# A change to a kernel

A Trainium2 kernel in raw Bass. Each change is traced through the code before it is run; then its result is given, and at the end why.

## The inputs

From the reference program:

~~~python
D_MODEL = 1024
BATCH = 1
SEQ = 256
DEPTH = 2
PLE_DIM = 256
N_MIXERS = 2
D_FF = 2816
FFN_HALF = 0.5
MLA_HEADS = 16
MLA_Q_RANK = 512
MLA_KV_RANK = 256
MLA_NOPE = 64
MLA_ROPE = 32
MLA_V = 64
ROPE_THETA = 10000.0
FOX_HEADS = 16
FOX_HEAD_DIM = 64
Q_BLOCK = 128
EPS = 1e-6
N_MLA_LAYERS = (DEPTH + N_MIXERS - 1) // N_MIXERS
N_FOX_LAYERS = DEPTH // N_MIXERS
DEPTH_2 = 1
BRANCH_W = D_MODEL // 2
POOL_WINDOWS = (2, 4, 8, 16)
N_POOL_GROUPS = len(POOL_WINDOWS)
POOL_GROUP_W = BRANCH_W // N_POOL_GROUPS
DILATED_GROUPS = ((128, 1), (512, 4), (2048, 16))
N_ATT_GROUPS = len(DILATED_GROUPS)
HEAD_DIM = 64
HEADS_PER_GROUP = BRANCH_W // HEAD_DIM
N_ATT_HEADS = N_ATT_GROUPS * HEADS_PER_GROUP
QKV_W = N_ATT_HEADS * HEAD_DIM
NUM_BUCKETS = 32
MAX_DISTANCE = 1024
IN_W = 2 * BRANCH_W + 3 * QKV_W + BRANCH_W + 2 * D_MODEL
RMS_EPS = 1e-6
NEG_INF = -1e30
_drawn_inputs = setup_inputs
def setup_inputs(seed=0):
    out = dict(first_inputs(seed))
    for name, value in second_inputs(seed + 1).items():
        if name != "x":
            out[name + "_2"] = value
    return out
def setup_inputs(seed=0):
    import zlib
    import numpy as np
    out = dict(_drawn_inputs(seed))
    spreads = {}
    factors = {'mla_g_q_lat': 3.292,
     'mla_g_qn': 3.404,
     'mla_g_kn': 3.43,
     'fox_g_qn': 3.068,
     'fox_g_kn': 2.706,
     'norm_gain_2': 3.971,
     'b_gate_2': 28.701,
     'rel_bias_2': 4.641,
     'pool_scale_2': 3.137}
    for name, (base, spread) in spreads.items():
        noise = np.random.default_rng([zlib.crc32(name.encode()), seed]).standard_normal(out[name].shape)
        drawn = base * np.exp(spread * noise) if base else spread * noise
        out[name] = __import__('jax').numpy.asarray(drawn.astype(out[name].dtype))
    for name, factor in factors.items():
        out[name] = (out[name] * factor).astype(out[name].dtype)
    return out
~~~

## The kernel

This version passes the check below. Parts that the changes do not touch are left out, as marked.

~~~python
from contextlib import ExitStack
import numpy as np
import concourse.bass as bass
from concourse import mybir
F32 = mybir.dt.float32
F32R = mybir.dt.float32r
BF16 = mybir.dt.bfloat16
I32 = mybir.dt.int32
ALU = mybir.AluOpType
ACT = mybir.ActivationFunctionType
AX = mybir.AxisListType.X
P = 128
S = 256
NT = S // P
D = 1024
DK = D // P
# ... lines 17 to 19 left out
H = 16
QR, KVR, ROPE, NOPE = 512, 256, 32, 64
DQ = NOPE + ROPE
LAT = QR + KVR + ROPE
HD = 64
# ... lines 25 to 27 left out
RING = 4
GC = 2048
NEG = -1.0e30
# ... lines 31 to 37 left out
B2_FILL = [0, 1, 2, 3, 4, 5, 6, 7, 8, 9, 10, 12, 14, 16, 17, 19]
B2_POOL, B2_MIX, B2_YAT, B2_YBT, B2_PA, B2_PB, B2_OUT = 11, 13, 15, 18, 20, 22, 24
B2_QKV = [(1, 2, 3), (4, 5, 6), (7, 8, 9)]
RES, RUN = 4, 64
UNITS = [(0, n) for n in range(4)] + [(1, n) for n in range(2)] + [(2, n) for n in range(2)]
NU = len(UNITS)
U_FILLS = (2 * NU, 2 * NU, 2 * NU, NU)
# ... lines 45 to 49 left out
def plan():
    sizes = {
        "norm": (0, 0, (1, 1, 1, 1), (4, 4, 4, 4)),
        "ffn": (33, 13, (6, 5, 0, 0), (6, 5, 0, 0)),
# ... lines 54 to 62 stand in the diff
             ("fox", "fox"), ("n6", "norm"), ("f3", "ffn_p"), ("n7", "norm"), ("p1", "ple"), ("n8", "norm"),
             ("b2", "b2")]
    g = q = 0
    f, r = [0] * 4, [0] * 4
    at = {}
    for name, kind in order:
        at[name] = (g, q, tuple(f), tuple(r))
# ... lines 70 to 72 left out
        r = [a + b for a, b in zip(r, dr)]
# ... lines 74 to 80 stand in the diff
S_FILL = 10
OT_READS = tuple(HEADS["mla"][1][b] + H for b in range(4))
OT_FILLS = tuple(HEADS["mla"][0][b] + (H // 2, H // 2, H, H)[b] for b in range(4))
# ... lines 84 to 101 stand in the diff
            return ctx.enter_context(nc.semaphore(name))
        top = [0]
        def sb(name, shape, dt=F32):
            n = int(np.prod(shape[1:])) * (2 if dt == BF16 else 4)
            t = nc.alloc_sbuf_tensor_at(name, list(shape), dt, offset=BASE + top[0])
            top[0] += (n + 31) // 32 * 32
            return t
        BASE = (nc.sbuf_base + 63) // 64 * 64
        raw = sb("raw", [P, RING, GC])
        wh = sb("wh", [P, RING, GC], F32R)
        wl = sb("wl", [P, RING, GC], F32R)
        h = sb("h", [P, NT, D])
        hn = sb("hn", [P, NT, D])
        x_at = top[0]
        xh = sb("xh", [P, DK, S], F32R)
        xl = sb("xl", [P, DK, S], F32R)
        ident = sb("ident", [P, P])
# ... lines 119 to 124 stand in the diff
        tab = sb("tab", [P, 2, NT, 4, 16])
        ssq = sb("ssq", [P, NT])
        rstd = sb("rstd", [P, NT])
        rstdp = sb("rstdp", [P, NT])
# ... lines 129 to 134 left out
        nmx = sb("nmx", [P, NT, NH2])
        rs = sb("rs", [P, NT, NH2])
        rin = sb("rin", [P, NT, NH2])
        bf = sb("bf", [P, H])
        mxp = sb("mxp", [P, 2, NT])
        fl = sb("fl", [P, 3, NT, H])
# ... lines 141 to 143 left out
            def x(name, shape, dt=F32, offset=None):
                n = int(np.prod(shape[1:])) * (2 if dt == BF16 else 4)
                o = at[0] if offset is None else offset
                at[0] = max(at[0], o + (n + 31) // 32 * 32)
                return nc.alloc_sbuf_tensor_at(name, list(shape), dt, offset=XB + o)
# ... lines 149 to 190 left out
        x = region()
# ... lines 192 to 206 stand in the diff
        zl = x("zl", [P, DK, S], F32R)
        gts = x("gts", [P, NT, 2 * D])
        o_g = (2 * 3 * NT * 512 + 2 * DK * S) * 4
        bands = x("bands", [P, 2, 4, S], offset=o_g)
        u = x("u", [P, NT, 512], offset=o_g + 8 * 1024)
        plT = x("plT", [P, 4, S], offset=o_g + 12 * 1024)
        wp = x("wp", [P, 4, P], offset=o_g + 16 * 1024)
# ... lines 214 to 219 stand in the diff
        bg = x("bg", [P, 4, 512], offset=o_t + 8 * 1024)
# ... lines 221 to 235 left out
        s_b = hn[:, 1, :].rearrange("p (t n) -> p t n", t=NT)
        acc_t = ctx.enter_context(nc.psum_tensor("acc", [P, NT, 2, 512], F32))
        M = ctx.enter_context(nc.psum_tensor("misc", [P, 4, 512], F32))
# ... lines 239 to 245 stand in the diff
        x_in = [sem(f"x_in{t}") for t in range(NT)]
# ... lines 247 to 250 left out
        oh_done = sem("oh_done")
        p_in = sem("p_in")
        raw_in = [sem(f"raw_in{i}") for i in range(RING)]
# ... lines 254 to 259 left out
        w_used = sem("w_used")
        acc_ready = sem("acc_ready")
        acc_read = [sem(f"acc_read{i}") for i in range(2)]
        m_ready = [sem(f"m_ready{i}") for i in range(4)]
        m_read = [sem(f"m_read{i}") for i in range(4)]
# ... lines 265 to 267 left out
        rstd_done = sem("rstd_done")
# ... lines 269 to 283 left out
        forget_exp = sem("forget_exp")
# ... lines 285 to 292 stand in the diff
        table_wide = sem("table_wide")
        angles = sem("angles")
        sines = sem("sines")
        v_step = sem("v_step")
# ... lines 297 to 304 stand in the diff
        combine_in = sem("combine_in")
# ... lines 306 to 312 left out
        def acc_reads(q):
            return 2 * (q // 2) + 2
        def tile_ready(eng, q, t, g, i=0, di=0):
            if t == 0 or g is None:
                eng.wait_ge(acc_ready, q + 1 + di * i)
            else:
                eng.wait_ge(w_used, g + 1 + 2 * di * i)
# ... lines 320 to 449 left out
        OH = {"mla": 0, "fox": 4, "b2": 4 + PAIRS}
        @block.tensor
        def _(pe):
# ... lines 453 to 464 left out
            def open_m(b, reads):
                if reads:
                    pe.wait_ge(m_read[b], reads)
            def products(dst, hi, lo, rhs_h, rhs_l, first, last):
                pe.matmul(dst, hi, rhs_h, start=first, stop=False)
                pe.matmul(dst, hi, rhs_l, start=False, stop=False)
                return pe.matmul(dst, lo, rhs_h, start=False, stop=last)
            def tall_group(g, q, ah_, al_, k0, kts, n, first, last, x_wait=None):
                s = g % RING
                for k in range(kts):
                    if x_wait:
                        for t in range(NT):
                            x_wait(t, k0 + k)
                    for t in range(NT):
                        mm = products(acc(q, t)[:, 0:n], ah_[:, k0 + k, t * P:(t + 1) * P],
                                      al_[:, k0 + k, t * P:(t + 1) * P],
                                      wh[:, s, k * n:(k + 1) * n], wl[:, s, k * n:(k + 1) * n],
                                      first and k == 0, last and k == kts - 1)
                        if last and t == 0 and k == kts - 1:
                            mm.then_inc(acc_ready, 1)
                mm.then_inc(w_used, 1)
# ... lines 486 to 531 left out
            def turn(b, cols, src, rows=P, m=ident):
                return pe.transpose(M[0:rows, b, cols], src, m[:, :])
# ... lines 534 to 542 left out
            def turn_h(name, r):
                def work():
                    rows_ready(pe, r, 0)
                    turn_rows(name, 0)
                return work
# ... lines 548 to 752 left out
            def even(i):
# ... lines 754 to 763 left out
                if 0 <= j < PAIRS:
                    fill = q + fox_fill(2 if j < PAIRS // 2 else 5)
                    if j % (PAIRS // 2) == 0:
                        pe.wait_ge(acc_read[fill % 2], acc_reads(fill))
                    pe.wait_ge(m_read[2], hr[2] + 2 * j + 1)
# ... lines 769 to 797 stand in the diff
                    for lane in range(2):
                        pe.wait_ge(fox_exp, 2 * j + lane + 1)
                        open_m(2 + lane, hr[2 + lane] + (2 * j, probs_at(j))[lane])
                        for n in range(3):
# ... lines 802 to 813 stand in the diff
                for k in range(2):
                    w = fox_group(n) + k
                    wait_group(g + w)
                    for half in range(2):
                        for j in range(2 * half, 2 * half + 2):
                            for t in range(NT):
# ... lines 820 to 823 left out
                                if t == 0 and k == 1 and j == 3:
                                    mm.then_inc(acc_ready, 1)
# ... lines 826 to 852 stand in the diff
                if t == NT - 1 and j % 2:
# ... lines 854 to 873 stand in the diff
                if i < NU:
                    grp, n = UNITS[i]
                    for c in B2_QKV[grp][0:2]:
                        fill = q + B2_FILL[c]
                        pe.wait_ge(acc_read[fill % 2], acc_reads(fill))
                    heads_ = [2 * n] if grp == 0 else [4 * n, 4 * n + 2]
                    for b in range(2):
                        open_m(b, r[b] + 2 * i)
                        for m, head in enumerate(heads_):
                            for t in range(NT):
                                o = (2 * m + t) * P
                                mm = turn(b, slice(o, o + P), qkv_of(b, grp, t, head, P))
                        mm.then_inc(m_ready[b], 1)
                if i:
# ... lines 888 to 894 stand in the diff
            def odd(i):
# ... lines 896 to 908 left out
# ... lines 909 to 916 stand in the diff
                        for m in range(2 if grp == 0 else 4):
                            lane, head = m % 2, (2 if grp == 0 else 4) * n + m
                            w = P if grp == 0 else 2 * P
                            dst = M[:, 2, t * w + m * HD:t * w + m * HD + HD]
# ... lines 921 to 930 left out
            def attend(w):
                i = (w - U_FIRST) // 2
                if 0 <= i <= NU:
                    (odd if (w - U_FIRST) % 2 else even)(i)
# ... lines 935 to 941 left out
            for c in range(len(B2_CHUNKS)):
# ... lines 943 to 947 left out
                for k in range(2):
                    w = 2 * c + k
                    wait_group(g + w)
# ... lines 951 to 956 stand in the diff
# ... lines 957 to 962 left out
                    mm.then_inc(acc_ready, 1)
# ... lines 964 to 993 left out
        def _(act):
# ... lines 995 to 1018 left out
            def split_to(n):
                for g in range(done[0], min(n, NGROUPS)):
                    split(g)
                done[0] = max(done[0], min(n, NGROUPS))
# ... lines 1023 to 1048 left out
            def scaled(r, t):
                act.wait_ge(rstd_done, NT * r + t + 1)
                return rstd[:, t:t + 1]
# ... lines 1052 to 1219 left out
            hf, hr = HEADS["fox"]
            def even(i):
                if i < PAIRS:
# ... lines 1223 to 1234 stand in the diff
                    act.wait_ge(m_ready[3], hf[3] + probs_at(j) + 1)
# ... lines 1236 to 1254 stand in the diff
                    if n == 0 and t:
                        split_to(g + 5)
                    tile_ready(act, fill, t, g + w + 1)
                    if c < 4:
# ... lines 1259 to 1261 left out
                        act.activation(sqf[:, m % 2, t, :], acc(fill, t), ACT.Square,
                                       scale=scaled(5, t)).then_inc(heads_sq, 1)
                    else:
                        act.activation(vf[:, t, 512 * (c - 4):512 * (c - 3)], acc(fill, t), ACT.Copy,
                                       scale=rstd[:, t:t + 1]).then_inc(acc_read[fill % 2], 1)
                    if n == 0:
# ... lines 1268 to 1284 stand in the diff
            ple("p1", "n7", 7, "n8", 8)
            g, q, f, r = PLAN["b2"]
            hf = HEADS["b2"][0]
            def even(i):
                if i < NU:
                    n = 256 if UNITS[i][0] == 0 else 512
                    act.wait_ge(m_ready[0], hf[0] + 2 * i + 1)
                    act.activation(qT2[:, 0:n], M[:, 0, 0:n], ACT.Copy, scale=HD ** -0.5).then_inc(m_read[0], 1)
# ... lines 1293 to 1295 left out
            def odd(i):
                if i < NU:
                    grp, n = UNITS[i]
                    for lane in range(2):
                        act.wait_ge(max_done, H + 2 * i + lane + 1)
                        for m in range(2 if grp == 0 else 4):
# ... lines 1302 to 1306 left out
                            e = act.activation(pr2[:, lane, cols], pr2[:, lane, cols], ACT.Exp,
                                               bias=nmx[:, t, j:j + 1], accum_out=rs[:, t, j:j + 1])
                        e.then_inc(exp_done, 1)
            def attend(w):
                i = (w - U_FIRST) // 2
# ... lines 1312 to 1318 stand in the diff
# ... lines 1319 to 1373 left out
        def _(dve):
            done = [2]
            steps = [0]
            def link(ins):
                steps[0] += 1
                ins.then_inc(v_step, 1)
                dve.wait_ge(v_step, steps[0])
# ... lines 1381 to 1398 left out
            def split_to(n):
                for g in range(done[0], min(n, NGROUPS)):
                    split(g)
                done[0] = max(done[0], min(n, NGROUPS))
# ... lines 1403 to 1413 left out
            def scaled(r, t):
                dve.wait_ge(rstd_done, NT * r + t + 1)
                return rstd[:, t:t + 1]
# ... lines 1417 to 1442 left out
            def head_constants():
                dve.memset(headg[:, 1:4], 1.0).then_inc(v_step, 1)
# ... lines 1445 to 1454 stand in the diff
            def rope_tables():
# ... lines 1456 to 1712 left out
            def scale_heads(m):
                n = m + m // 2
                fill = q + fox_fill(n)
                if n == 0:
                    dve.wait_ge(acc_read[fill % 2], acc_reads(fill))
                for t in range(NT):
                    dve.wait_ge(heads_rstd, 8 + 2 * m + t + 1)
                    o = heads3((qf, kf)[m % 2][:, t, 512 * (m // 2):512 * (m // 2) + 512], HD)
                    e = dve.tensor_tensor(o, o if n == 0 else heads3(acc(fill, t), HD),
                                          hrs[:, t, 8 * (m % 2):8 * (m % 2) + 8].unsqueeze(2).to_broadcast([P, 8, HD]),
                                          ALU.mult)
                    if n:
                        e.then_inc(acc_read[fill % 2], 1)
            def even(i):
                if i < PAIRS:
                    dve.wait_ge(m_ready[1], hf[1] + 2 * i + 1)
                    dve.tensor_scalar(kTf[:, :], M[:, 1, 0:S], headg[:, 3:4], None, ALU.mult).then_inc(m_read[1], 1)
                j = i - 2
                if 0 <= j < PAIRS:
                    dve.wait_ge(m_ready[2], hf[2] + 2 * j + 2)
                    dve.wait_ge(rin_done, H + j + 1)
                    dve.tensor_tensor(hn[:, :, j * P:(j + 1) * P].rearrange("p t (l d) -> p t l d", l=2),
                                      M[:, 2, 0:2 * P].rearrange("p (t l d) -> p t l d", t=NT, l=2),
# ... lines 1736 to 1764 stand in the diff
                    dve.tensor_copy(pTf[:, 0, :], M[:, 2, 0:3 * P]).then_inc(m_read[2], 1)
# ... lines 1766 to 1805 stand in the diff
            g, q, _, _ = PLAN["b2"]
            hf, hr = HEADS["b2"]
            def even(i):
                if i < NU:
                    n = 256 if UNITS[i][0] == 0 else 512
                    dve.wait_ge(m_ready[1], hf[1] + 2 * i + 1)
# ... lines 1812 to 1815 left out
            def odd(i):
# ... lines 1817 to 1839 left out
                if i:
                    grp, n = UNITS[i - 1]
                    w = P if grp == 0 else 2 * P
                    dve.wait_ge(m_ready[2], hf[2] + 2 * i)
# ... lines 1844 to 1846 left out
            def attend(w):
                i = (w - U_FIRST) // 2
# ... lines 1849 to 1855 stand in the diff
                nm, sm = groups(nmx[:, :, :]), groups(rs[:, :, :])
# ... lines 1857 to 1860 left out
                dve.wait_ge(m_read[2], hr[2] + 2 * NU)
# ... lines 1862 to 1874 left out
            for c, (what, j) in enumerate(B2_CHUNKS):
                fill = q + B2_FILL[c]
# ... lines 1877 to 1891 stand in the diff
# ... lines 1892 to 1954 left out
        def _(pool):
            steps = [0]
            def link(ins):
                steps[0] += 1
                ins.then_inc(p_step, 1)
                pool.wait_ge(p_step, steps[0])
# ... lines 1961 to 2015 left out
            for j in range(NRUN):
                pool.dma_start(scratch[:, j, :, :], bass.AP(compact, 128 * j, [[TAB, H8], [0, RUN], [1, 128]]))\
# ... lines 2018 to 2029 stand in the diff
                    o = hrs[:, t, 8 * (c % 2):8 * (c % 2) + 8]
                    link(pool.tensor_scalar(o, hss[:, t, 8 * (c % 2):8 * (c % 2) + 8], 1.0 / HD, EPS,
# ... lines 2032 to 2063 stand in the diff
                    pool.wait_ge(m_ready[2 * t + b], PLAN["n8"][2][2 * t + b] + 1)
            pool.wait_ge(h_out, 16)
            for n in range(2):
                pool.dma_start(h[RUN * n:RUN * n + RUN, :, :],
                               bass.AP(h_d, n * D, [[RES * D, RUN], [2 * D, NT], [1, D]])).then_inc(hp_in, 16)
# ... lines 2069 to 2136 left out
    at = np.arange(S) % RES * RUN + np.arange(S) // RES
# ... lines 2138 to 2174 left out
~~~

## The check

Each version is built for the chip and then run in the instruction-level simulator with its race detector on. The run must end, and the outputs must be finite and agree with the reference within bounds. A version can fail by a data race, a semaphore race, a deadlock, NaN or inf, wrong values, a read of memory that it has not written, or a refusal by the build. The simulator fills memory that was never written with NaN and refuses most reads of bytes that still belong to an earlier tile. The race detector takes semaphore waits and drains, with what follows from them, as order. Queue order serves between TensorE's matmuls and transposes, except in the row-tile case below; on another engine it does not order a compute instruction's write after an earlier compute instruction's read, whatever the distance. It also counts as data races, when nothing orders them, two engines on one PSUM bank and 32-partition quadrant, reads included; two matmuls from different row tiles of one tiling mode into one bank and quadrant; and two Pool instructions in which different Q7 cores both read or both write the same 16 partitions, the cores being counted from each operand's start partition. A wait on an engine's compute instruction covers its earlier compute instructions. Most reads of SBUF or PSUM bytes last written under another tensor's name are refused, padding included.

## Change 1, to the kernel above

~~~diff
--- before.py
+++ after.py
@@ -54,9 +54,10 @@
         "ffn_t": (33, 13, (6, 5, 0, G3), (6, 5, 0, G3)),
         "ffn_p": (33, 13, (6, 5, 1, 0), (6, 5, 1, 0)),
         "mla": (14, 12 + H, (H // 2 + 2, H // 2 + 2, H + 2, H + 1), (H + 2, H + 2, H + 2, H + 1)),
-        "fox": (17, 9, (H, H, H, H + 1), (H, H, H, H + 1)),
+        "fox": (17, 9, (H, H, H, H + 3), (H, H, H, H + 3)),
         "ple": (5, 4, (0, 0, 0, 0), (0, 0, 0, 0)),
-        "b2": (40, 26, U_FILLS, U_FILLS),
+        "b2": (40, 26, tuple([n + 2 * (b == 3) for b, n in enumerate(U_FILLS)]),
+               tuple([n + 2 * (b == 3) for b, n in enumerate(U_FILLS)])),
     }
     order = [("n0", "norm"), ("f0", "ffn_t"), ("n1", "norm"), ("mla", "mla"), ("n2", "norm"),
              ("f1", "ffn_p"), ("n3", "norm"), ("p0", "ple"), ("n4", "norm"), ("f2", "ffn"), ("n5", "norm"),
@@ -74,7 +75,7 @@
     return at, g
 PLAN, NGROUPS = plan()
 def heads_at():
-    before = {"mla": (1, 1, 1, 0), "fox": (0, 0, 0, 2), "b2": (0, 0, 0, 0)}
+    before = {"mla": (1, 1, 1, 0), "fox": (0, 0, 0, 3), "b2": (0, 0, 0, 2)}
     return {n: tuple([a + b for a, b in zip(PLAN[n][x], before[n])] for x in (2, 3)) for n in before}
 HEADS = heads_at()
 TABLE_AT = (2, 4, 6)
@@ -84,18 +85,19 @@
 B2_END = tuple(HEADS["b2"][1][b] + U_FILLS[b] for b in range(4))
 PAIRS = H // 2
 FOX_CHUNKS = [0, 2, 4, 1, 3, 5]
-FOX_TURN = {4: (0, 1), 5: (2,), 6: (3,), 7: (4,), 8: (5,), 9: (6,), 10: (7,)}
-FOX_AT = {(7, 1): (0,), (8, 0): (1,), (8, 1): (2,), (9, 0): (3,), (9, 1): (4,), (10, 0): (5,), (10, 1): (6,),
-          (11, 0): (7,), (12, 1): (8,)}
-FOX_REST = 9
+FOX_TURN = {j + 3: j for j in range(PAIRS)}
+FOX_AT = {(7, 0): 0, (8, 0): 1, (8, 1): 2, (10, 0): 3, (10, 1): 4, (12, 0): 5, (12, 1): 6}
+FOX_REST = 7
+FOX_BLOCKS = ((0, 0), (1, 1), (1, 0))
+FOX_SPLITS = (9, 11, 13, 17)
 def fox_fill(n):
     return n + (n > 0)
 def fox_group(n):
     return 0 if n == 0 else 1 + 2 * n
 def probs_at(j):
-    return j + max(0, j - 2)
+    return j + max(0, j - 1)
 def turned_at(e):
-    return min(e - 1, PAIRS) + e - 4
+    return min(e - 1, PAIRS) + e - 3
 def build(nc, I, out):
     with ExitStack() as ctx:
         def sem(name):
@@ -119,6 +121,7 @@
         tri = sb("tri", [P, P])
         ones = sb("ones", [P, P])
         identb = sb("identb", [P, P], BF16)
+        nidentb = sb("nidentb", [P, P], BF16)
         causal = sb("causal", [P, 2 * P], BF16)
         gains = sb("gains", [P, 82])
         headg = sb("headg", [P, 4])
@@ -192,15 +195,16 @@
         qf = x("qf", [P, NT, D])
         kf = x("kf", [P, NT, D])
         vf = x("vf", [P, NT, D])
-        negc = x("negc", [P, NT, H, P])
-        diag = x("diag", [P, H, P])
+        decay = x("decay", [P, NT, H, P])
+        oh = x("oh", [P, DK, S], F32R)
         qTf = x("qTf", [P, S])
         kTf = x("kTf", [P, S])
         prf = x("prf", [P, 2, 2, 3 * P])
         pTf = x("pTf", [P, 2, 3 * P])
-        sqf = x("sqf", [P, 2, NT, 512])
+        ol = x("ol", [P, DK, S], F32R)
+        sqf = x("sqf", [P, 2, NT, 512], offset=8 * 1024 * 5 + 16 * 1024 - 8 * 1024 + 11 * 1024)
         crows = x("crows", [NT * H, P])
-        causal_n = x("causal_n", [P, P])
+        flT = x("flT", [H, S])
         x = region()
         qkv = x("qkv", [P, 2, 3, NT, 512])
         zh = x("zh", [P, DK, S], F32R)
@@ -214,6 +218,7 @@
         pr2 = x("pr2", [P, 2, 512])
         pT2 = x("pT2", [P, 2, 512])
         win = x("win", [P, 2, 1024])
+        prow = pr2[0:1, 0, 0:S]
         o_t = o_g + 16 * 1024 + 4 * P * 4
         yah = x("yah", [P, 4, S], F32R, offset=o_t)
         yal = x("yal", [P, 4, S], F32R, offset=o_t + 4 * S * 4)
@@ -239,7 +244,6 @@
         scratch = nc.dram_tensor("bias_by_offset", (H8, NRUN, RUN, 128), F32, kind="Internal")
         compact = nc.dram_tensor("bias_table", (H8, TAB), F32, kind="Internal")
         decay_d = nc.dram_tensor("decay_rows", (NT, H, P), F32, kind="Internal")
-        rstd_d = nc.dram_tensor("rstd_by_token", (S,), F32, kind="Internal")
         h_d = nc.dram_tensor("h_by_token", (S, D), F32, kind="Internal")
         def acc(q, t):
             return acc_t[:, t, q % 2, :]
@@ -285,8 +289,6 @@
         forget_in = sem("forget_in")
         decay_out = sem("decay_out")
         decay_in = sem("decay_in")
-        decay_mask = sem("decay_mask")
-        fox_max = sem("fox_max")
         fox_exp = sem("fox_exp")
         const_ready = sem("const_ready")
         table_out = sem("table_out")
@@ -297,8 +299,6 @@
         p_step = sem("p_step")
         win_in = [sem(f"win_in{i}") for i in range(2)]
         bg_in = sem("bg_in")
-        rstd_out = sem("rstd_out")
-        rstdp_in = sem("rstdp_in")
         h_out = sem("h_out")
         hp_in = sem("hp_in")
         b2_small = sem("b2_small")
@@ -769,29 +769,32 @@
                     pe.wait_ge(m_read[3], hr[3] + probs_at(j) + 1)
                     for lane in range(2):
                         v = vf[:, :, (2 * j + lane) * HD:(2 * j + lane + 1) * HD]
-                        for t, blocks in enumerate((((0, 0),), ((1, 0), (2, 1)))):
+                        for t, blocks in enumerate((((0, 0),), ((1, 1), (2, 0)))):
                             for n, (col, kt) in enumerate(blocks):
                                 mm = pe.matmul(M[:, 2, t * P + lane * HD:t * P + (lane + 1) * HD],
                                                pTf[:, lane, col * P:(col + 1) * P], v[:, kt, :],
                                                start=n == 0, stop=n == len(blocks) - 1)
                     mm.then_inc(m_ready[2], 1)
                 if i in FOX_TURN:
+                    j = FOX_TURN[i]
                     open_m(3, hr[3] + turned_at(i))
-                    for n, j in enumerate(FOX_TURN[i]):
-                        pe.wait_ge(m_read[2], hr[2] + 2 * j + 2)
-                        for t in range(NT):
-                            mm = turn(3, slice(n * S + t * P, n * S + (t + 1) * P), hn[:, t, j * P:(j + 1) * P])
+                    pe.wait_ge(m_read[2], hr[2] + 2 * j + 2)
+                    for t in range(NT):
+                        mm = turn(3, slice(t * P, (t + 1) * P), hn[:, t, j * P:(j + 1) * P])
                     mm.then_inc(m_ready[3], 1)
             def odd(i):
                 if i < PAIRS:
                     for b in range(2):
                         pe.wait_ge(m_read[b], hr[b] + 2 * i + 1)
-                    for t, w in enumerate((P, S)):
+                    for lane in range(2):
+                        pe.matmul(M[:, lane, 0:S], nidentb[:, :],
+                                  causal[:, P:2 * P].unsqueeze(1).to_broadcast([P, NT, P]), start=True, stop=False)
+                    for n, (t, kt) in enumerate(FOX_BLOCKS):
                         for lane in range(2):
                             rows = slice(lane * HD, (lane + 1) * HD)
-                            mm = pe.matmul(M[:, lane, t * P:t * P + w], qTf[rows, t * P:(t + 1) * P], kTf[rows, 0:w],
-                                           start=True, stop=True)
-                            if t:
+                            mm = pe.matmul(M[:, lane, n * P:(n + 1) * P], qTf[rows, t * P:(t + 1) * P],
+                                           kTf[rows, kt * P:(kt + 1) * P], start=t != kt, stop=n > 0)
+                            if n == 2:
                                 mm.then_inc(m_ready[lane], 1)
                 j = i - 1
                 if 0 <= j < PAIRS:
@@ -802,12 +805,21 @@
                             mm = turn(2 + lane, slice(n * P, (n + 1) * P), prf[:, j % 2, lane, n * P:(n + 1) * P])
                         mm.then_inc(m_ready[2 + lane], 1)
             def attend(at):
-                for n in FOX_AT.get(at, ()):
+                if at in FOX_AT:
+                    n = FOX_AT[at]
                     (odd if n % 2 else even)(n // 2)
             first_fill("n5", 5, g, q)
             open_acc(q + 1)
             wait_group(g + 2)
-            tall_group(g + 2, q + 1, xh, xl, 0, DK, H, True, True)
+            s = (g + 2) % RING
+            for k in range(DK):
+                w = slice(k * H, (k + 1) * H)
+                mm = pe.matmul(acc(q + 1, 0)[0:H, 0:S], wh[:, s, w], xh[:, k, :], start=k == 0, stop=False)
+                if k == DK - 1:
+                    mm.then_inc(acc_ready, 1)
+                pe.matmul(acc(q + 1, 0)[0:H, 0:S], wh[:, s, w], xl[:, k, :], start=False, stop=False)
+                mm = pe.matmul(acc(q + 1, 0)[0:H, 0:S], wl[:, s, w], xh[:, k, :], start=False, stop=k == DK - 1)
+            mm.then_inc(w_used, 1)
             for n in range(1, 6):
                 fill = q + fox_fill(n)
                 open_acc(fill)
@@ -826,27 +838,34 @@
                         if half:
                             mm.then_inc(w_used, 1)
                         attend((w, half))
-                    if n == 1 and k == 0:
-                        pe.wait_ge(forget_in, 2)
-                        open_m(3, r[3])
-                        pe.matmul(M[:, 3, 0:H], tri[:, :], fl[:, 2, 0, :], start=True, stop=True)
-                        pe.matmul(M[:, 3, H:2 * H], ones[:, :], fl[:, 2, 0, :], start=True, stop=False)
-                        pe.matmul(M[:, 3, H:2 * H], tri[:, :], fl[:, 2, 1, :], start=False,
-                                  stop=True).then_inc(m_ready[3], 1)
-                    if n == 1 and k == 1:
-                        pe.wait_ge(m_read[3], r[3] + 1)
-                        turn(3, slice(0, P), fl[:, 0, :, :].rearrange("p t h -> p (t h)"), NT * H).then_inc(m_ready[3], 1)
+                        if (w, half) == (3, 0):
+                            pe.wait_ge(acc_read[(q + 1) % 2], acc_reads(q + 1))
+                            open_m(3, r[3])
+                            for t in range(NT):
+                                mm = pe.transpose(M[:, 3, t * H:(t + 1) * H], flT[:, t * P:(t + 1) * P],
+                                                  ident[0:H, 0:H])
+                            mm.then_inc(m_ready[3], 1)
+                        if (w, half) == (4, 1):
+                            pe.wait_ge(forget_in, 2)
+                            open_m(3, r[3] + 1)
+                            pe.matmul(M[:, 3, 0:H], tri[:, :], fl[:, 2, 0, :], start=True, stop=True)
+                            pe.matmul(M[:, 3, H:2 * H], ones[:, :], fl[:, 2, 0, :], start=True, stop=False)
+                            pe.matmul(M[:, 3, H:2 * H], tri[:, :], fl[:, 2, 1, :], start=False,
+                                      stop=True).then_inc(m_ready[3], 1)
+                        if (w, half) == (5, 0):
+                            open_m(3, r[3] + 2)
+                            turn(3, slice(0, P), fl[:, 0, :, :].rearrange("p t h -> p (t h)"), NT * H)\
+                                .then_inc(m_ready[3], 1)
             def o_rows(j, t):
                 s = (g + 13 + j // 2) % RING
-                if t == 0 or j < 5:
+                if t == 0:
                     wait_group(g + 13 + j // 2)
-                    e = min(i for i in FOX_TURN if j in FOX_TURN[i])
-                    pe.wait_ge(m_read[3], hr[3] + turned_at(e) + 1)
+                    pe.wait_ge(m_read[3], hr[3] + turned_at(j + 3) + 1)
                 for n in range(2):
                     if j == 0:
                         open_tile(q + 7 + n, t)
                     w = slice((j % 2) * D + n * 512, (j % 2) * D + (n + 1) * 512)
-                    mm = products(acc(q + 7 + n, t), xh[:, j, t * P:(t + 1) * P], xl[:, j, t * P:(t + 1) * P],
+                    mm = products(acc(q + 7 + n, t), oh[:, j, t * P:(t + 1) * P], ol[:, j, t * P:(t + 1) * P],
                                   wh[:, s, w], wl[:, s, w], j == 0, j == DK - 1)
                     if j == DK - 1 and t == 0:
                         mm.then_inc(acc_ready, 1)
@@ -854,20 +873,19 @@
                     mm.then_inc(w_used, 1)
             for n in range(FOX_REST, 2 * PAIRS + 3):
                 (odd if n % 2 else even)(n // 2)
-                if n >= 10:
-                    o_rows((n - 10) // 2, (n - 10) % 2)
-            o_rows(4, 1)
-            o_rows(5, 0)
+                if n >= 8:
+                    o_rows((n - 8) // 2, (n - 8) % 2)
             even(PAIRS + 2)
             o_rows(6, 0)
             o_rows(7, 0)
-            for j in (5, 6, 7):
-                if j == 7:
-                    turn_h("n6", 6)()
-                o_rows(j, 1)
+            o_rows(5, 1)
+            o_rows(6, 1)
+            turn_h("n6", 6)()
+            o_rows(7, 1)
             ffn("f3", "n6", 6, "n7", 7, with_p=1)
             ple("p1", "n7", 7, "n8", 8)
             g, q, f, r = PLAN["b2"]
+            hr = HEADS["b2"][1]
             def qkv_of(n, grp, t, head, w):
                 return qkv[:, grp % 2, n, t, head * HD:head * HD + w]
             def even(i):
@@ -888,7 +906,7 @@
                     j = i - 1
                     for lane in range(2):
                         pe.wait_ge(exp_done, 2 * j + lane + 1)
-                        open_m(2 + lane, r[2 + lane] + (2 - lane) * j)
+                        open_m(2 + lane, hr[2 + lane] + (2 - lane) * j)
                         for m in range(4):
                             mm = turn(2 + lane, slice(m * P, m * P + P), pr2[:, lane, m * P:m * P + P])
                         mm.then_inc(m_ready[2 + lane], 1)
@@ -909,8 +927,8 @@
                 if i:
                     j = i - 1
                     grp, n = UNITS[j]
-                    pe.wait_ge(m_read[2], r[2] + 2 * j + 1)
-                    pe.wait_ge(m_read[3], r[3] + j + 1)
+                    pe.wait_ge(m_read[2], hr[2] + 2 * j + 1)
+                    pe.wait_ge(m_read[3], hr[3] + j + 1)
                     fill = q + B2_FILL[B2_QKV[grp][2]]
                     pe.wait_ge(acc_read[fill % 2], acc_reads(fill))
                     for t in range(NT):
@@ -951,6 +969,22 @@
                     tall_group(g + w, q + B2_FILL[c], zh, zl, 4 * k, 4, 512, k == 0, k == 1,
                                ready if c == 0 else None)
                     attend(w)
+                    if w == 1:
+                        pe.wait_ge(rstd_done, NT * 9)
+                        open_m(3, r[3])
+                        by_rest = ident[:, :].rearrange("p (j a) -> p a j", a=RES)
+                        for n in range(NT):
+                            dst = M[0:1, 3, n * P:(n + 1) * P].rearrange("p (a t j) -> p a t j", a=2, t=NT)
+                            for t in range(NT):
+                                mm = pe.matmul(dst[:, :, t, :], rstd[:, t:t + 1], by_rest[:, 2 * n:2 * n + 2, :],
+                                               start=True, stop=True)
+                        mm.then_inc(m_ready[3], 1)
+                    if w == 2:
+                        open_m(3, r[3] + 1)
+                        for n in range(NT):
+                            mm = pe.matmul(M[:, 3, n:n + 1], prow[:, n * P:(n + 1) * P], ones[0:1, 0:1],
+                                           start=True, stop=True)
+                        mm.then_inc(m_ready[3], 1)
                 if c == 10:
                     fill = q + B2_POOL
                     open_acc(fill)
@@ -1223,12 +1257,9 @@
                     act.wait_ge(m_ready[0], hf[0] + 2 * i + 1)
                     act.activation(qTf[:, :], M[:, 0, 0:S], ACT.Copy, scale=headg[:, 2:3]).then_inc(m_read[0], 1)
                 if i in FOX_TURN:
-                    js = FOX_TURN[i]
+                    j = FOX_TURN[i]
                     act.wait_ge(m_ready[3], hf[3] + turned_at(i) + 1)
-                    act.wait_ge(w_used, g + (12 if i == 4 else 13))
-                    act.activation(xh[:, js[0]:js[-1] + 1, :],
-                                   M[:, 3, 0:len(js) * S].rearrange("p (k n) -> p k n", n=S),
-                                   ACT.Copy).then_inc(oh_done, len(js))
+                    act.activation(oh[:, j, :], M[:, 3, 0:S], ACT.Copy).then_inc(oh_done, 1)
             def odd(i):
                 j = i - 1
                 if 0 <= j < PAIRS:
@@ -1236,19 +1267,27 @@
                     act.activation(pTf[:, 1, :], M[:, 3, 0:3 * P], ACT.Copy).then_inc(m_read[3], 1)
                 if i < PAIRS:
                     for lane in range(2):
-                        act.wait_ge(fox_max, 2 * i + lane + 1)
+                        act.wait_ge(m_read[lane], hr[lane] + 2 * i + 2)
                         for t, (a, b) in enumerate(((0, P), (P, 3 * P))):
                             part = prf[:, i % 2, lane, a:b]
-                            e = act.activation(part, part, ACT.Exp, bias=nmx[:, t, 2 * i + lane:2 * i + lane + 1],
+                            e = act.activation(part, part, ACT.Exp, scale=-1.0, bias=nmx[:, t, 2 * i + lane:2 * i + lane + 1],
                                                accum_out=rs[:, t, 2 * i + lane:2 * i + lane + 1])
                         e.then_inc(fox_exp, 1)
             def attend(at):
-                for n in FOX_AT.get(at, ()):
+                if at in FOX_AT:
+                    n = FOX_AT[at]
                     (odd if n % 2 else even)(n // 2)
             for n, c in enumerate(FOX_CHUNKS):
                 w, fill = fox_group(n), q + fox_fill(n)
                 for k in range(2 if n else 0):
                     split_to(g + w + k + 3)
+                    if n == 1 and k == 0:
+                        act.wait_ge(m_read[3], r[3] + 1)
+                        act.activation(fl[:, 1, :, :], fl[:, 0, :, :], ACT.Abs).then_inc(forget_exp, 1)
+                        act.wait_ge(forget_exp, 1)
+                        act.activation(fl[:, 1, :, :], fl[:, 1, :, :], ACT.Exp, scale=-1.0).then_inc(forget_exp, 1)
+                        act.wait_ge(forget_exp, 2)
+                        act.activation(fl[:, 1, :, :], fl[:, 1, :, :], ACT.Ln, bias=1.0).then_inc(forget_exp, 1)
                     for half in range(2):
                         attend((w + k, half))
                 for t in range(NT):
@@ -1268,17 +1307,10 @@
                         if t == 0:
                             act.wait_ge(acc_read[q % 2], acc_reads(q - 2))
                         act.activation(qf[:, t, 0:512], acc(q, t), ACT.Copy).then_inc(acc_read[q % 2], 1)
-                if n == 0:
-                    act.wait_ge(acc_read[(q + 1) % 2], acc_reads(q + 1))
-                    act.activation(fl[:, 1, :, :], fl[:, 0, :, :], ACT.Abs).then_inc(forget_exp, 1)
-                    act.wait_ge(forget_exp, 1)
-                    act.activation(fl[:, 1, :, :], fl[:, 1, :, :], ACT.Exp, scale=-1.0).then_inc(forget_exp, 1)
-                    act.wait_ge(forget_exp, 2)
-                    act.activation(fl[:, 1, :, :], fl[:, 1, :, :], ACT.Ln, bias=1.0).then_inc(forget_exp, 1)
             for n in range(FOX_REST, 2 * PAIRS + 5):
                 (odd if n % 2 else even)(n // 2)
-                if n in (10, 13):
-                    split_to(g + 16 + (n == 13))
+                if n in FOX_SPLITS:
+                    split_to(g + 16 + FOX_SPLITS.index(n))
             split_to(g + 19)
             norm("n6", 6)
             ffn("f3", 6)
@@ -1312,7 +1344,7 @@
                 if 0 <= i <= NU:
                     (odd if (w - U_FIRST) % 2 else even)(i)
             def scaledp(t):
-                act.wait_ge(rstdp_in, 32)
+                act.wait_ge(m_read[3], HEADS["b2"][1][3])
                 return rstdp[:, t:t + 1]
             for c, (what, j) in enumerate(B2_CHUNKS):
                 fill = q + B2_FILL[c]
@@ -1445,10 +1477,11 @@
                 link(dve.memset(headg[:, 0:1], DQ ** -0.5))
                 steps[0] += 1
                 dve.wait_ge(v_step, steps[0])
-                for n, scale in enumerate((DQ ** -0.5, 1.0, HD ** -0.5, 1.0)):
+                for n, scale in enumerate((DQ ** -0.5, 1.0, -HD ** -0.5, 1.0)):
                     rows = HD if n < 2 else P
                     link(dve.tensor_scalar(headg[0:rows, n:n + 1], hraw[0:rows, n:n + 1], scale, None, ALU.mult))
                 link(dve.tensor_copy(identb[:, :], ident[:, :]))
+                link(dve.tensor_scalar(nidentb[:, :], ident[:, :], -1.0, None, ALU.mult))
                 dve.memset(causal[:, 0:P], 0.0)
                 link(dve.tensor_copy(causal[:, P:2 * P], causal_f[:, :]))
                 link(dve.memset(rb[32:33, :], NEG))
@@ -1736,29 +1769,27 @@
                                       rin[:, :, 2 * j:2 * j + 2].unsqueeze(3).to_broadcast([P, NT, 2, HD]),
                                       ALU.mult).then_inc(m_read[2], 1)
                 if i in FOX_TURN:
-                    js = FOX_TURN[i]
-                    dve.wait_ge(oh_done, OH["fox"] + js[-1] + 1)
-                    dve.tensor_tensor(xl[:, js[0]:js[-1] + 1, :],
-                                      M[:, 3, 0:len(js) * S].rearrange("p (k n) -> p k n", n=S),
-                                      xh[:, js[0]:js[-1] + 1, :].bitcast(F32), ALU.subtract).then_inc(m_read[3], 1)
+                    j = FOX_TURN[i]
+                    dve.wait_ge(oh_done, OH["fox"] + j + 1)
+                    dve.tensor_tensor(ol[:, j, :], M[:, 3, 0:S], oh[:, j, :].bitcast(F32), ALU.subtract)\
+                       .then_inc(m_read[3], 1)
             def odd(i):
                 if i < PAIRS:
                     if i >= 2:
                         dve.wait_ge(m_ready[3], hf[3] + probs_at(i - 2) + 1)
-                    if i % 4 == 0:
-                        dve.wait_ge(decay_mask, i // 4 + 1)
+                    if i == 0:
+                        dve.wait_ge(decay_in, 16 * NT)
                     for lane in range(2):
                         head = 2 * i + lane
                         dve.wait_ge(m_ready[lane], hf[lane] + 2 * i + 2)
                         pv = prf[:, i % 2, lane, :]
-                        dve.tensor_tensor_reduce(pv[:, 0:P], M[:, lane, 0:P], diag[:, head, :], 1.0, -3.0e38,
-                                                 ALU.add, ALU.max, mxp[:, lane, 0:1])
+                        dve.tensor_tensor_reduce(pv[:, 0:P], M[:, lane, 0:P], decay[:, 1, head, :], 1.0, 3.0e38,
+                                                 ALU.add, ALU.min, nmx[:, 0, head:head + 1])
                         dve.tensor_tensor_reduce(pv[:, P:3 * P].rearrange("p (t k) -> p t k", t=NT),
                                                  M[:, lane, P:3 * P].rearrange("p (t k) -> p t k", t=NT),
-                                                 negc[:, :, head, :], 1.0, -3.0e38,
-                                                 ALU.add, ALU.max, mxp[:, lane, 1:2]).then_inc(m_read[lane], 1)
-                        dve.wait_ge(m_read[lane], hr[lane] + 2 * i + 2)
-                        dve.tensor_scalar(nmx[:, :, head], mxp[:, lane, :], -1.0, None, ALU.mult).then_inc(fox_max, 1)
+                                                 decay[:, :, head, :], 1.0, 3.0e38,
+                                                 ALU.add, ALU.min, nmx[:, 1, head:head + 1])\
+                           .then_inc(m_read[lane], 1)
                 j = i - 1
                 if 0 <= j < PAIRS:
                     dve.wait_ge(m_ready[2], hf[2] + 2 * j + 1)
@@ -1766,40 +1797,46 @@
                     dve.wait_ge(fox_exp, 2 * j + 2)
                     dve.reciprocal(rin[:, :, 2 * j:2 * j + 2], rs[:, :, 2 * j:2 * j + 2]).then_inc(rin_done, 1)
             def attend(at):
-                for n in FOX_AT.get(at, ()):
+                if at in FOX_AT:
+                    n = FOX_AT[at]
                     (odd if n % 2 else even)(n // 2)
             split_to(g + 5)
             sum_heads(0)
+            dve.wait_ge(w_used, g + 3)
+            dve.tensor_copy(flT[:, :], acc(q + 1, 0)[0:H, 0:S]).then_inc(acc_read[(q + 1) % 2], NT)
+            scale_heads(0)
+            dve.wait_ge(m_ready[3], f[3] + 1)
             for t in range(NT):
-                tile_ready(dve, q + 1, t, g + 2)
-                dve.scalar_tensor_tensor(fl[:, 0, t, :], acc(q + 1, t)[:, 0:H], scaled(5, t), bf[:, :],
-                                         ALU.mult, ALU.add).then_inc(acc_read[(q + 1) % 2], 1)
-            scale_heads(0)
-            dve.wait_ge(forget_exp, 3)
-            for t in range(NT):
-                dve.scalar_tensor_tensor(fl[:, 2, t, :], fl[:, 0, t, :], 0.0, fl[:, 1, t, :],
-                                         ALU.min, ALU.subtract).then_inc(forget_in, 1)
+                e = dve.scalar_tensor_tensor(fl[:, 0, t, :], M[:, 3, t * H:(t + 1) * H], scaled(5, t), bf[:, :],
+                                             ALU.mult, ALU.add)
+            e.then_inc(m_read[3], 1)
             for n in range(1, 6):
                 m = n - n // 3
                 for k in range(2):
                     w = fox_group(n) + k
+                    attend((w, 0))
                     split_to(g + w + 3)
-                    if n == 1 and k == 1:
-                        dve.wait_ge(m_ready[3], f[3] + 1)
-                        dve.tensor_scalar(fl[:, 0, :, :], M[:, 3, 0:2 * H].rearrange("p (t h) -> p t h", t=NT), -1.0,
-                                          None, ALU.mult).then_inc(m_read[3], 1)
-                    for half in range(2):
-                        attend((w, half))
-                if n == 1:
-                    dve.wait_ge(m_ready[3], f[3] + 2)
-                    dve.tensor_copy(crows[:, :], M[0:NT * H, 3, 0:P]).then_inc(m_read[3], 1)
+                    if w == 3:
+                        dve.wait_ge(forget_exp, 3)
+                        for t in range(NT):
+                            dve.scalar_tensor_tensor(fl[:, 2, t, :], fl[:, 0, t, :], 0.0, fl[:, 1, t, :],
+                                                     ALU.min, ALU.subtract).then_inc(forget_in, 1)
+                    if w == 4:
+                        dve.wait_ge(m_ready[3], f[3] + 2)
+                        dve.tensor_copy(fl[:, 0, :, :], M[:, 3, 0:2 * H].rearrange("p (t h) -> p t h", t=NT))\
+                           .then_inc(m_read[3], 1)
+                    if w == 5:
+                        dve.wait_ge(m_ready[3], f[3] + 3)
+                        dve.tensor_copy(crows[:, :], M[0:NT * H, 3, 0:P]).then_inc(m_read[3], 1)
+                    attend((w, 1))
                 if n % 3 < 2:
                     sum_heads(m)
+                    split_to(g + w + 4)
                     scale_heads(m)
             for n in range(FOX_REST, 2 * PAIRS + 5):
                 (odd if n % 2 else even)(n // 2)
-                if n in (10, 13):
-                    split_to(g + 16 + (n == 13))
+                if n in FOX_SPLITS:
+                    split_to(g + 16 + FOX_SPLITS.index(n))
             matrix_out(g + 13, q + 7, 6, "n6")
             ffn("f3", 6, "n7")
             ple("p1", "n7", 7, "n8")
@@ -1849,7 +1886,6 @@
                 if 0 <= i <= NU:
                     (odd if (w - U_FIRST) % 2 else even)(i)
             def scaledp(t):
-                dve.wait_ge(rstdp_in, 32)
                 return rstdp[:, t:t + 1]
             def combine():
                 groups = lambda ap: ap.rearrange("p t (g h) -> p t g h", g=G3)
@@ -1877,15 +1913,24 @@
                 for k in range(2):
                     w = 2 * c + k
                     split_to(g + w + 3)
+                    if w == 1:
+                        dve.wait_ge(m_ready[3], hf[3] - 1)
+                        dve.tensor_copy(prow, M[0:1, 3, 0:S]).then_inc(m_read[3], 1)
+                    if w == 2:
+                        dve.wait_ge(m_ready[3], hf[3])
+                        dve.tensor_copy(rstdp[:, :], M[:, 3, 0:NT]).then_inc(m_read[3], 1)
+                        dve.wait_ge(m_read[3], hr[3])
+                        for t in range(NT):
+                            dve.tensor_scalar(u[:, t, :], acc(q + B2_FILL[0], t), rstdp[:, t:t + 1], None, ALU.mult)\
+                               .then_inc(acc_read[(q + B2_FILL[0]) % 2], 1)
                     attend(w)
                     if w == B2_COMBINE:
                         combine()
                     if k == 1:
                         for t in range(NT):
-                            if what in ("k", "a_in"):
+                            if what == "k":
                                 tile_ready(dve, fill, t, g + w)
-                                dve.tensor_scalar(qkv[:, j % 2, 1, t, :] if what == "k" else u[:, t, :],
-                                                  acc(fill, t), scaledp(t), None, ALU.mult)\
+                                dve.tensor_scalar(qkv[:, j % 2, 1, t, :], acc(fill, t), scaledp(t), None, ALU.mult)\
                                    .then_inc(acc_read[fill % 2], 1)
                             elif what == "g":
                                 tile_ready(dve, fill, t, g + w)
@@ -2018,12 +2063,6 @@
                     .then_inc(table_wide, 16)
             for r in range(2, 6):
                 norm(r)
-            def mask_decay(half):
-                heads = slice(8 * half, 8 * half + 8)
-                by_head = causal_n[:, :].unsqueeze(1).to_broadcast([P, 8, P])
-                pool.tensor_tensor(diag[:, heads, :], negc[:, 0, heads, :], by_head, ALU.add)
-                pool.tensor_tensor(negc[:, 1, heads, :], negc[:, 1, heads, :], by_head, ALU.add)\
-                    .then_inc(decay_mask, 1)
             for c in range(4):
                 for t in range(NT):
                     pool.wait_ge(heads_ss, 8 + 2 * c + t + 1)
@@ -2032,32 +2071,19 @@
                                             ALU.mult, ALU.add))
                     link(pool.tensor_tensor(o, o, mhalf[:, 0:8], ALU.pow))
                     pool.tensor_scalar(o, o, rstd[:, t:t + 1], None, ALU.mult).then_inc(heads_rstd, 1)
-                if c == 0:
-                    link(pool.tensor_tensor(causal_n[:, :], tri[:, :], ident[:, :], ALU.subtract))
-                    link(pool.tensor_scalar(causal_n[:, :], causal_n[:, :], NEG, None, ALU.mult))
+                if c == 1:
                     pool.wait_ge(m_read[3], HEADS["fox"][1][3])
                     pool.dma_start(decay_d[:, :, :], crows[:, :]).then_inc(decay_out, 16)
                     pool.wait_ge(decay_out, 16)
-                    pool.dma_start(negc[:, :, :, :], bass.AP(decay_d, 0, [[0, P], [1, NT * H * P]]))\
-                        .then_inc(decay_in, 16)
-                if c == 1:
-                    pool.wait_ge(decay_in, 16)
-                    mask_decay(0)
-                if c == 3:
-                    mask_decay(1)
+                    for n in range(NT):
+                        pool.dma_start(decay[:, n, :, :], bass.AP(decay_d, (1 - n) * H * P, [[0, P], [1, H * P]]))\
+                            .then_inc(decay_in, 16)
             pool.wait_ge(m_ready[3], PLAN["n6"][2][3])
             pool.dma_start(p_n[:, :, :], I["p"][1, 0].rearrange("(t p) n -> p t n", p=P)).then_inc(p_in, 16)
             for r in range(6, 9):
                 norm(r)
             q = PLAN["b2"][1]
             hr = HEADS["b2"][1]
-            pool.wait_ge(rstd_done, NT * 9)
-            pool.dma_start(bass.AP(rstd_d, 0, [[1, P], [P, NT]]), rstd[:, :],
-                           allow_slow_non_contiguous=True).then_inc(rstd_out, 16)
-            pool.wait_ge(rstd_out, 16)
-            for n in range(2):
-                pool.dma_start(rstdp[RUN * n:RUN * n + RUN, :], bass.AP(rstd_d, n, [[RES, RUN], [2, NT]]),
-                               allow_slow_non_contiguous=True).then_inc(rstdp_in, 16)
             pool.dma_start(bass.AP(h_d, 0, [[D, P], [P * D, NT], [1, D]]), h[:, :, :]).then_inc(h_out, 16)
             for t in range(NT):
                 for b in range(2):
~~~

### Trace

1. The hunks, in order.
   - `plan`/`heads_at`: bank-3 counts become H+3 for fox and U_FILLS[3]+2 for b2; `before` becomes 3 and 2.
   - `FOX_TURN`, `FOX_AT`, `FOX_SPLITS`, `probs_at` and `turned_at` change the schedule.
   - `nidentb` is new. The fox region gains `decay`, `oh`, `ol`, `flT`, with `sqf` over `ol`. `prow` lies inside `pr2`. Some semaphores and `rstd_d` go.
   - PE: new score blocks with a negated mask, the forget projection turned to [16,256], new bank-3 turns, `o_rows` on `oh`/`ol`, and `rstdp` through two PE steps.
   - ACT: exp with `scale=-1.0`, bias straight from `nmx`.
   - DVE: min-reduces, moved splits, the `flT` copy, and `u` moved to w==2.
   - Pool: `mask_decay` and the `rstd` DMAs go; `decay` is loaded by two DMAs.

2. Region bytes: qf, kf, vf 24K, decay to 40K, oh to 48K, qTf/kTf to 50K, prf to 56K, pTf to 59K, ol 59K–67K. The `sqf` offset is 40+16-8+11 = 59K, so it covers `ol` exactly. `crows` and `flT` end at 68.5K. In b2, `o_t` is 40+16+2 = 58K and `bg` ends at 74K, so the fox region does not set the maximum. `nidentb` adds 256 bytes.

3. Does DVE's write of `ol` race its read of `sqf`? The last `sum_heads(3)` comes at n=4. `scale_heads(3)` then waits `heads_rstd`, which Pool raises after `heads_ss`. The first `ol` write is `even(3)` at (12,1). That chain orders the write after the read, and the ACT write before it. `ol` is then read under its own name.

4. Bank-3 order in fox after the three setup uses: probs j at step 2j+3, turn j at 2j+6. This gives p0=0, p1=1, t0=2, p2=3, t1=4, and finally p7=13, t6=14, t7=15. `probs_at` gives 0, 1, 3, ..., 13; `turned_at(3)`=2, (4)=4, (9)=14, (10)=15. That is 16 uses plus 3, or 19 = H+3.

5. Are signs and blocks right? q is scaled by -HD**-0.5, so the scores are -s. `nidentb` times `causal` gives +1e30 where masked. `fl[:,0]` is now copied unnegated, so v = -s + c_k. `nmx` is min(v), and exp(-v + min v) is the original softmax. Blocks are (0,0), (1,1), (1,0). `decay[:,1]` holds key tile 0 and `decay[:,0]` tile 1, from offset `(1-n)*H*P`. The first reduce uses `decay[:,1]`; the second uses tiles 1 then 0. The value product takes col 1 with kt 1 and col 2 with kt 0. All agree.

6. Do the accumulate flags hold? The mask has `start=True` over 0:S. Blocks 0 and 1 have `start` False and add. Block 2 has `start=True` on 2P:3P. The Trainium skill's PSUM page says first_mm clears bits across the whole bank, not data. Nothing adds to 0:2P afterwards, and 2P:3P is overwritten, so the sums stand. Lane rows 0 and 64 still go to separate banks. The mask is a full-height product, another tiling mode. The mask's destination is [P,256] and its moving operand [P,2,128]: 256 elements each, but whether the builder accepts differing ranks is not printed.

7. ACT now waits `m_read[lane]` at hr+2i+2. Bank 0 gets 2i+1 from ACT's own q copy and 2i+2 from DVE's second reduce. The next q copy follows this wait on ACT, so it cannot fill the count. The first reduce precedes the counted one on DVE and is covered. `prf` reuse waits the PE turn of i-2. `decay_in` is waited at 32, both DMAs in full.

8. Forget path. The PE matmul stationary is [P,16], output [16,256], with three products per k. The early `acc_ready` increment is harmless because DVE waits `w_used` g+3, raised by the last product. The copy adds NT=2 to `acc_read`, meeting `acc_reads(q+1)`. PE at (3,0) turns `flT` to [128,16] per token tile. DVE forms `fl[:,0]` and raises r+1; ACT runs Abs, Exp, Ln; DVE at w==3 waits `forget_exp` 3 and raises `forget_in`; PE at (4,1) forms the sums; DVE at w==4 overwrites `fl[:,0]` after m_ready f+2, hence after both its earlier readers. PE at (5,0) opens on r+2.

9. Does that chain close into a cycle? Before w=3 both splitters have reached g+5, so groups g+3 and g+4 are ready. Group g+5 is split by DVE at w==3 before it waits on ACT; ACT splits it before waiting on m_read. (5,0) needs g+5 only. Pool blocks on `crows` at c==1 after its `heads_rstd` increments, so `scale_heads(1)` passes first. At w=7, 8, 10 and 12, DVE's `attend((w,0))` needs group g+w, already split by the previous pass's `g+w+2`.

10. Tail splits: step 9 needs w_used g+12, step 11 needs g+13, both finished. Step 13 splits g+17 over g+13's slot, released by `o_rows(1,1)` at step 11. Step 17 needs g+14's slot, released by `o_rows(3,1)` at step 15. `o_rows(4,0)` at 16 uses g+15 from step 9. `o_rows(5,0)` at 18 needs turn 5, made at 16; (6,0) and (7,0) follow `even(10)`. The wait on DVE's `m_read[3]` also covers ACT's `oh`, through `oh_done`.

11. `rstdp`: `by_rest` picks column 4j+a, so position a'·64+t·32+j receives rstd of token 128t+4j+a. The removed DMA put token 4i+n+2t at partition 64n+i, column t, the same permutation. Partition-0 `prow` times `ones[0:1,0:1]` gives each column. m_ready runs hf-1, hf; m_read runs r+1, r+2. DVE waits hr[3] before using `rstdp`, and ACT's `scaledp` waits the same total. `u` reads fill 0 after PE's later bank-3 work, which follows group 1; PE reopens that slot only at w=4. `pr2` is rewritten by attention after DVE has seen the PE read of `prow`. PE waits `rstd_done` 18 before it begins, so norm 8 and the layer before it are behind.

12. Bank counts in b2: PE's attention uses `hr` for bank 3 in the printed places, and `B2_END` adds U_FILLS to HEADS. The left-out lines (1817–1839, 1302–1306) cannot be checked; nothing printed contradicts them.

13. No fault follows from the printed lines. The riskiest new access is the score group that mixes a mask add with a late `start=True` in one bank; the block order keeps the sums, since only the last block restarts. What remains is the builder's view of the broadcast mask operand and unprinted uses of the removed names. The forecast is a pass.

Verdict before the run: it passes the check (chance of passing: 75 in 100).

### Result

The version passed the check. It also gave the right result on a Trainium2 chip.

## Why change 1 passed

A near version deadlocked:

~~~text
DeadlockException: Deadlock detected!
simulate(): machine quiescent with 12 timeline(s) still parked — deadlock:
  Core 0: ACT waits for PE, PE waits for ACT.
  The program has branches, so an instruction said to be still to come may never run.
  Core 0: ACT is stuck at I-7495 (Activation, kernel.py:1258): m_ready0 (Sem129) is 34 and must be >= 35. PE I-3797 (Matmult, kernel.py:533) would add 1, but comes 15 instructions after I-3781, where PE is stuck; 37 more instructions would add to it.
[cut]
~~~

From that version to this one:

~~~diff
--- before.py
+++ after.py
@@ -794,5 +794,5 @@
                             rows = slice(lane * HD, (lane + 1) * HD)
                             mm = pe.matmul(M[:, lane, n * P:(n + 1) * P], qTf[rows, t * P:(t + 1) * P],
-                                           kTf[rows, kt * P:(kt + 1) * P], start=t != kt, stop=True)
+                                           kTf[rows, kt * P:(kt + 1) * P], start=t != kt, stop=n > 0)
                             if n == 2:
                                 mm.then_inc(m_ready[lane], 1)
@@ -2072,5 +2072,5 @@
                     link(pool.tensor_tensor(o, o, mhalf[:, 0:8], ALU.pow))
                     pool.tensor_scalar(o, o, rstd[:, t:t + 1], None, ALU.mult).then_inc(heads_rstd, 1)
-                if c == 0:
+                if c == 1:
                     pool.wait_ge(m_read[3], HEADS["fox"][1][3])
                     pool.dma_start(decay_d[:, :, :], crows[:, :]).then_inc(decay_out, 16)
~~~

The easiest place to break was where Pool waits for `crows`. The change moves `dve.tensor_copy(crows[:, :], ...)` to `if w == 5`, that is n = 2, k = 0. Before it, at the end of n = 1, DVE runs `scale_heads(1)`, which waits `heads_rstd` at 8 + 2·1 + t + 1. Pool gives those two increments in its c = 1 pass.

With `if c == 1:` the wait `pool.wait_ge(m_read[3], HEADS["fox"][1][3])` follows them, so DVE passes on to w = 5. The next `scale_heads(2)` comes at the end of n = 3, after w = 5.

With `if c == 0:` Pool waits for the `crows` copy before it serves c = 1, while DVE waits for c = 1 before it copies: a cycle. The kernel before the change kept `c == 0` safely, because its copy stood before `scale_heads(1)`.

The message shows the stall downstream. The printed plan gives `m_ready[0]` 6 norms + 3·6 for the ffns + 10 for mla = 34 at fox's start; ACT wants 35, the first `even(0)` at (7, 0). PE likely stopped at n = 3, whose accumulator slot `scale_heads(1)` must release; the cut message does not name Pool or DVE. The rule comes from the code: a wait must not precede increments that its own producer needs.

The trace in hindsight. The forecast was right. For the deadlock, step 9 decided it: "Pool blocks on `crows` at c==1 after its `heads_rstd` increments, so `scale_heads(1)` passes first". Step 12 rested on left-out lines. The pass settles step 6's doubt whether the builder takes the broadcast mask operand beside a destination of another rank, and step 13's doubt about unprinted uses of removed names.

To carry over. When a copy that another engine waits for moves later in a pipelined loop, check every wait its producing engine meets before it, and that the waiting engine gives those increments before it blocks.
